# A change to a kernel

A Trainium2 kernel in raw Bass. Each change is traced through the code before it is run; then its result is given, and at the end why.

## The inputs

From the reference program:

~~~python
D_MODEL = 1024
BATCH = 1
SEQ = 256
DEPTH = 2
N_MIXERS = 2
N_MOBA = (DEPTH + 1) // 2
N_GDN = DEPTH // 2
MOBA_HEAD_DIM = 128
MOBA_HEADS = D_MODEL // MOBA_HEAD_DIM
MOBA_WIDTH = MOBA_HEADS * MOBA_HEAD_DIM
MOBA_BLOCK = 256
MOBA_TOP_K = 3
MOBA_Q_CHUNK = 64
MOBA_IN = 4 * MOBA_WIDTH
GDN_HEAD_DIM = 128
GDN_HEADS = D_MODEL // GDN_HEAD_DIM
GDN_WIDTH = GDN_HEADS * GDN_HEAD_DIM
GDN_CONV = 4
GDN_CHUNK = 64
GDN_IN = 4 * GDN_WIDTH + 2 * GDN_HEADS
DEEPNORM_ALPHA = (2.0 * DEPTH) ** 0.25
DEEPNORM_BETA = (8.0 * DEPTH) ** -0.25
LN_EPS = 1e-5
RMS_EPS = 1e-6
L2_EPS = 1e-6
ADA_INIT_SCALE = 0.1
NEG = -1e30
DEPTH_2 = 1
F32 = jnp.float32
EPS = 1e-6
MEM_LEN = 256
GRID_W = 64
CONV_W = 3
ML_HEADS = 4
ML_HEAD_DIM = 128
ML_WIDTH = ML_HEADS * ML_HEAD_DIM
ML_CHUNK = 64
NA_HEADS = 8
NA_HEAD_DIM = 64
NA_WIDTH = NA_HEADS * NA_HEAD_DIM
NA_WIN_ROWS_MAX = 8
NA_WIN_COLS = 16
XA_HEADS = 4
XA_HEAD_DIM = 128
XA_WIDTH = XA_HEADS * XA_HEAD_DIM
N_BRANCHES = 3
D_FF = 2816
def setup_inputs(seed=0):
    out = dict(first_inputs(seed))
    for name, value in second_inputs(seed + 1).items():
        if name != "x":
            out[name + "_2"] = value
    return out
def setup_inputs(seed=0):
    import zlib
    import numpy as np
    out = dict(_drawn_inputs(seed))
    spreads = {}
    factors = {'ln_g': 3.083,
     'gdn_norm_w': 25.836,
     'b_ml_igate_2': 64.0,
     'b_ml_conv_2': 21.582,
     'ml_norm_g_2': 19.131,
     'na_rpb_2': 28.637,
     'mem_norm_g_2': 8.0,
     'b_merge_gate_2': 8.0,
     'b_ffn_conv_2': 20.674,
     'ln_b': 4.091,
     'ffn_norm_g_2': 5.72}
    for name, (base, spread) in spreads.items():
        noise = np.random.default_rng([zlib.crc32(name.encode()), seed]).standard_normal(out[name].shape)
        drawn = base * np.exp(spread * noise) if base else spread * noise
        out[name] = __import__('jax').numpy.asarray(drawn.astype(out[name].dtype))
    for name, factor in factors.items():
        out[name] = (out[name] * factor).astype(out[name].dtype)
    return out
~~~

## The kernel

This version passes the check below. Parts that the changes do not touch are left out, as marked.

~~~python
from contextlib import ExitStack
import numpy as np
import concourse.bass as bass
from concourse import mybir
F32 = mybir.dt.float32
F32R = mybir.dt.float32r
ALU = mybir.AluOpType
ACT = mybir.ActivationFunctionType
X = mybir.AxisListType.X
P = 128
D = 1024
KT = D // P
S = 256
NEG = -1e30
DEPTH = 2
ALPHA = (2.0 * DEPTH) ** 0.25
LN_EPS = 1e-5
EPS = 1e-6
FF = 2816
FT = FF // P
UNIT = 8
GROUP = 4
PAIR = 2
# ... lines 24 to 29 left out
FIRST = {}
_n = 0
for _name, _count in STAGES:
    FIRST[_name] = _n
    _n += _count
UNITS = _n
# ... lines 36 to 41 stand in the diff
          ("a_log", 1), ("dt_bias", 1), ("b_ig", 1), ("b_fg", 1)]
PCOL = {}
_n = 0
for _name, _count in PARAMS:
    PCOL[_name] = _n
    _n += _count
NPARAM = _n
CONSTS = [("ident", P), ("fw", 3 * P), ("bw", 3 * P), ("neg", 3 * P), ("level", LEVELS * P), ("colmask", S),
          ("pick", 31)]
CCOL = {}
_n = 0
for _name, _count in CONSTS:
    CCOL[_name] = _n
    _n += _count
NCONST = _n
ML_ROWS = 36
# ... lines 58 to 61 left out
def _program(nc, io, ctx):
    def sb(name, shape, dt=F32):
        return ctx.enter_context(nc.sbuf_tensor(name, shape, dt))
    turns = {
# ... lines 66 to 70 left out
        ("_scores", "_logits", "_max", "_probs", "_turned_p", "_pt", "_pv", "_out"):
# ... lines 72 to 78 stand in the diff
    for kinds, order in turns.items():
        for kind in kinds:
            at = 0
# ... lines 82 to 85 left out
    def sem(name):
        name = shared.get(name, name)
        if name not in sems:
            sems[name] = ctx.enter_context(nc.semaphore(name))
        return sems[name]
    def after(name, n):
        return sem(name), n + start.get(name, 0)
# ... lines 93 to 95 left out
    in_hi = sb("in_hi", [P, FT, S], F32R)
    in_lo = sb("in_lo", [P, FT, S], F32R)
    x_t = sb("x_t", [P, KT, S])
    proj = sb("proj", [P, 32, S])
    params = sb("params", [P, NPARAM])
    consts = sb("consts", [P, NCONST])
    gdn_wg = sb("gdn_wg", [P, KT, 16])
    ml_wg = sb("ml_wg", [P, KT, 2 * ML_ROWS])
    cs = sb("cs", [P, KT])
    mod = sb("mod", [P, 2, 24])
    stat = sb("stat", [P, 2, S])
    ln_bias = sb("ln_bias", [P, 2, KT])
# ... lines 108 to 111 left out
    small = sb("small", [P, 2, 16])
    work = sb("work", [P, 5 * 1024])
    memkv = sb("memkv", [P, 8, S])
    mem_vnat = sb("mem_vnat", [P, 2, 4 * P])
    ps = ctx.enter_context(nc.psum_tensor("ps", [P, 8, 512], F32))
    def area(at, *shape, of=work):
        v = of[:, at:at + int(np.prod(shape))]
        return v.rearrange("p (a b) -> p a b", a=shape[0]) if len(shape) == 2 else v
    acc = area(0, 4, D)
# ... lines 121 to 129 stand in the diff
    eb = [area(2048, 4, S), area(1024, 4, S)]
    ml_vnat = area(0, 2, 4 * P)
    wsum = area(3584, 2, S)
    gsq = area(4096, 4, S)
    lsq = area(2048, 12, S)
    osq = [area(1024, 4, S), area(2048, 4, S)]
# ... lines 136 to 143 stand in the diff
    ident = consts[:, CCOL["ident"]:CCOL["ident"] + P]
    ones = consts[:, CCOL["fw"]:CCOL["fw"] + P]
# ... lines 146 to 148 left out
    def param(name, k=0, n=1, rows_=P):
        return params[0:rows_, PCOL[name] + k:PCOL[name] + k + n]
# ... lines 151 to 153 left out
    def half(bank, k):
        return ps[:, bank, k * S:(k + 1) * S]
    def flat(t):
        return t.rearrange("p a b -> p (a b)")
    loaded, hi_done, lo_done, unit_done, taken = (sem(n) for n in
        ("pair_loaded", "unit_hi", "unit_lo", "unit_multiplied", "bank_taken"))
    def all_taken(name, n=None):
        return GROUP + FIRST[name] + (COUNT[name] if n is None else n)
    block = ctx.enter_context(nc.Block())
# ... lines 163 to 172 stand in the diff
                sp.wait_ge(lo_done, at * RAW * PAIR + PAIR * (g - RAW + 1))
            sp.dma_start(raw[:, g % RAW, :], src).then_inc(sem(f"slot_in{g % RAW}"), 16)
            if i is not None or g >= 2:
                sp.wait_ge(sem(f"slot_in{(g - 2) % RAW}"), at * 16 + 16 * ((g - 2) // RAW + 1))
                sp.sem_inc(loaded, 1)
# ... lines 178 to 186 left out
        for g in range(8):
            load(g, io["ada"][g])
        with sp.Fori(0, 8) as i:
# ... lines 190 to 195 stand in the diff
            load_stage(name, 0, head)
# ... lines 197 to 206 left out
    def _(pe):
        def unit(u, tag=None, base=0):
            for n, (w, a) in enumerate(((w_hi, in_hi), (w_hi, in_lo), (w_lo, in_hi))):
                for k in range(UNIT):
                    if tag and n < 2:
                        pe.wait_ge(*after(f"{tag}_{('hi', 'lo')[n]}", k + 1))
# ... lines 213 to 226 stand in the diff
                pe.wait_ge(taken, FIRST[name] + n + 1)
                unit(n % GROUP, tag if n == 0 else None, base)
# ... lines 229 to 242 left out
        def transposes(src, tiles, banks, name, per_bank=2):
            for t in range(tiles):
                bank = banks[(t // 2) % len(banks)]
                if t % 2 == 0 and t // 2 >= len(banks):
                    pe.wait_ge(*after(f"{name}_natural", t // 2 - len(banks) + 1))
                for c in range(2):
                    mm = pe.transpose(ps[:, bank, (t % 2) * S + c * P:(t % 2) * S + (c + 1) * P],
                                      src[:, t, c * P:(c + 1) * P], ident)
# ... lines 251 to 263 stand in the diff
                mm.then_inc(sem(f"{name}_scores"), 1)
            scores(0)
            for h in range(heads):
# ... lines 267 to 271 left out
                if h >= 1:
                    pe.wait_ge(*after(f"{name}_pt", h))
# ... lines 274 to 283 stand in the diff
                for kt in range(2):
# ... lines 285 to 291 stand in the diff
                for n in range(KT):
                    mm = pe.matmul(ps[:, 7, c * KT + n:c * KT + n + 1], acc[:, c, n * P:(n + 1) * P], ones[:, 0:1],
                                   start=True, stop=True)
            mm.then_inc(sem(name), 1)
# ... lines 296 to 311 stand in the diff
        def sum_squares(tag):
# ... lines 313 to 496 left out
        for h in range(4):
# ... lines 498 to 509 left out
            mm.then_inc(sem("ml_turned_p"), 1)
# ... lines 511 to 517 stand in the diff
        transposes(proj[:, 24:28, :], 4, (4, 5), "na_v")
# ... lines 519 to 535 left out
        first = FIRST["branch"]
# ... lines 537 to 547 left out
        first = FIRST["ffn_down"]
        with pe.Fori(0, 2) as i:
            for u in range(12):
# ... lines 551 to 559 stand in the diff
    def _(act):
        act_in = [0]
        def link(ins):
            act_in[0] += 1
            ins.then_inc(sem("act_chain"), 1)
            act.wait_ge(*after("act_chain", act_in[0]))
        def high_part(r, u, i=None, stride=0):
# ... lines 567 to 570 left out
            else:
                act.wait_ge(loaded, i * (stride // PAIR) + (r // PAIR + 1))
                slot = (i * (stride // PAIR) + r // PAIR) % RAW
                src = raw[:, bass.ds(slot, 1), c].rearrange("p a b -> p (a b)")
            act.copy(w_hi[:, u, :], src).then_inc(hi_done, 1)
# ... lines 576 to 582 stand in the diff
            with act.Fori(first_group, first_group + groups) as i:
                for u in range(GROUP):
                    act.wait_ge(unit_done, i * GROUP + (first + u + 1))
                    evac(i, u)
                    high_part(LOADED[name] + STRIDE[name] + u, u, i, STRIDE[name])
        def plain(dst):
            def evac(i, u):
                act.copy(dst[:, bass.ds(i * GROUP + u, 1), :], ps[:, u:u + 1, 0:S]).then_inc(taken, 1)
            return evac
        def split(tag, tiles, src, ready, ready_at, base=0):
            for k in range(tiles):
                act.wait_ge(*after(ready, ready_at(k)))
                act.copy(in_hi[:, base + k, :], src(k)).then_inc(sem(f"{tag}_hi"), 1)
# ... lines 596 to 610 left out
        act.sem_inc(taken, GROUP)
        act.wait_ge(*after("params_in", 16))
        act.activation(cs[:], param("c", 0, 8), ACT.Silu).then_inc(sem("cs_ready"), 1)
        act.wait_ge(*after("cs_ready", 1))
# ... lines 615 to 621 stand in the diff
                act.copy(dst[:, :, 2 * g * P:2 * (g + 1) * P].rearrange("p c (t d) -> p t c d", t=2),
                         ps[:, banks[g % len(banks)], :].rearrange("p (t c d) -> p t c d", t=2, c=2)
                         ).then_inc(sem(f"{name}_natural"), 1)
        def attention(name, heads, finish, beside=None):
            for h in range(heads + 1):
# ... lines 627 to 633 stand in the diff
                if beside and h >= 1:
                    beside(2 * h - 1)
                if h >= 1:
                    finish(h - 1)
                if beside and h < heads:
                    beside(2 * h)
                if h < heads:
# ... lines 641 to 654 stand in the diff
        squares("ln0", x_t, "ln0_centred")
# ... lines 656 to 752 left out
        for n in range(KT):
# ... lines 754 to 768 left out
            if n in (5, 6):
                for k in range(4 * (n - 5), 4 * (n - 4)):
                    act.wait_ge(*after("mix_h", k + 1))
                    act.copy(in_hi[:, k, :], h_t[:, k, :]).then_inc(sem("in5_hi"), 1)
        natural("mem_v", 4, (4, 5), mem_vnat)
        act.wait_ge(*after("ml_pre", 2))
# ... lines 775 to 784 stand in the diff
# ... lines 785 to 788 left out
        act.activation(proj[:, 12:16, :], proj[:, 12:16, :], ACT.Sigmoid).then_inc(sem("ml_o"), 1)
# ... lines 790 to 799 left out
        for h in range(4):
            if h < 3:
                ml_exp(h + 1)
            for n in (20 + 3 * h, 21 + 3 * h):
                stream("w_in", n, proj[:, n, :])
# ... lines 805 to 811 stand in the diff
        natural("na_v", 4, (4, 5), vnat)
# ... lines 813 to 821 left out
        def gate(n):
            act.wait_ge(unit_done, FIRST["merge"] + n + 1)
            act.activation(proj[:, n, :], half(n % GROUP, 0), ACT.Identity, bias=param("merge_b", n)).then_inc(taken, 1)
            high("merge", n + GROUP)
        act.wait_ge(*after("in6m_lo", 4))
# ... lines 827 to 833 stand in the diff
        split("in7", KT, lambda k: h_t[:, k, :], "merged", lambda k: 9 + k // 2)
        root_table()
        for n in range(KT):
            high("w_out", n + GROUP)
            act.wait_ge(taken, all_taken("w_out", n + 1))
# ... lines 839 to 859 stand in the diff
                high("ffn_down", n + GROUP)
# ... lines 861 to 867 left out
    def _(dve):
        count = [0]
        def link(ins):
            count[0] += 1
            ins.then_inc(sem("dve_chain"), 1)
            dve.wait_ge(*after("dve_chain", count[0]))
        def unit_at(r, i=None, stride=0):
            c = slice((r % PAIR) * UNIT * P, (r % PAIR + 1) * UNIT * P)
            if i is None:
                return raw[:, (r // PAIR) % RAW, c]
            slot = (i * (stride // PAIR) + r // PAIR) % RAW
            return raw[:, bass.ds(slot, 1), c].rearrange("p a b -> p (a b)")
        def low_part(src, u):
# ... lines 881 to 887 stand in the diff
        def project(name, before=None, first_group=0, groups=None):
            groups = COUNT[name] // GROUP if groups is None else groups
            with dve.Fori(first_group, first_group + groups) as i:
                for u in range(GROUP):
                    if before:
                        before(i, u)
                    low_in_loop(name, i, u)
        def split(tag, tiles, src, base=0):
            for k in range(tiles):
                dve.wait_ge(*after(f"{tag}_hi", k + 1))
                dve.tensor_tensor(in_lo[:, base + k, :], src(k), in_hi[:, base + k, :].bitcast(F32), ALU.subtract
                                  ).then_inc(sem(f"{tag}_lo"), 1)
# ... lines 900 to 920 left out
        def modulation(at, chunks, name):
            flat_mod, one_plus = mod[:].rearrange("p a b -> p (a b)"), KT if at == 0 else 4 * KT
            dve.wait_ge(*after(name, 1))
            link(dve.tensor_tensor(flat_mod[:, KT * at:KT * (at + chunks)], ps[:, 7, 0:KT * chunks],
                                   param("ada_b", KT * at, KT * chunks), ALU.add))
            scale = flat_mod[:, one_plus:one_plus + KT]
            link(dve.tensor_scalar(scale, scale, 1.0, None, ALU.add))
        modulation(0, 2, "mod_first")
        dve.wait_ge(*after("x_in", 16))
        for k in range(KT):
            dve.tensor_scalar(h_t[:, k, :], x_t[:, k, :], mod[:, 0, 8 + k:9 + k], mod[:, 0, k:k + 1], ALU.mult, ALU.add
# ... lines 932 to 938 stand in the diff
                dve.wait_ge(lo_done, i * 8 + r)
                a = acc[:, bass.ds(i // 2, 1), :].rearrange("p a b -> p (a b)")
                dve.scalar_tensor_tensor(a, unit_at(r, i, 8), cs[:, bass.ds((i % 2) * GROUP + u, 1)], a,
# ... lines 942 to 952 stand in the diff
                    dve.wait_ge(*after(f"{name}_scores", h + 1))
                    if h >= 2:
# ... lines 955 to 961 stand in the diff
                if h < heads:
                    dve.wait_ge(*after(f"{name}_exp", 2 * h + 2))
# ... lines 964 to 970 stand in the diff
                if beside and h < heads:
                    beside(2 * h)
        def low_of(name, base, h, rows_):
            dve.wait_ge(*after(f"{name}_high", h + 1))
            p0 = rows_ * (h % 2) if rows_ == 64 else 0
            t = h // 2 if rows_ == 64 else h
            dve.tensor_tensor(in_lo[p0:p0 + rows_, base + t, :], ps[p0:p0 + rows_, 7, 0:S],
# ... lines 978 to 996 stand in the diff
            if gate is None:
                dve.tensor_tensor(x_t[:, n, :], x_t[:, n, :], y, ALU.add).then_inc(taken, 1)
            else:
                dve.scalar_tensor_tensor(x_t[:, n, :], y, gate, x_t[:, n, :], ALU.mult, ALU.add).then_inc(taken, 1)
# ... lines 1001 to 1011 left out
        def low_input(tag, k, src, base=0):
# ... lines 1013 to 1261 left out
                              ).then_inc(sem("ml_rms"), 1)
# ... lines 1263 to 1281 stand in the diff
                ins = dve.tensor_tensor(dst, gate, out, ALU.mult)
            else:
                ins = dve.tensor_tensor(gate, gate, out, ALU.mult)
            ins.then_inc(taken, 1)
# ... lines 1286 to 1302 left out
        for m in range(2):
            dve.memset(cin[m][:, 0:1], 0.0).then_inc(sem("edges"), 1)
# ... lines 1305 to 1329 stand in the diff
                residual("ffn_down", n // 3, unit=n)
# ... lines 1331 to 1336 left out
    def _(pool):
# ... lines 1338 to 1341 left out
        def total(tag, src, ready):
            for k in range(1, KT):
                pool.wait_ge(*ready(k))
                if k == 1:
                    ins = pool.tensor_tensor(stat[:, 0, :], src[:, 0, :], src[:, 1, :], ALU.add)
                else:
# ... lines 1348 to 1354 stand in the diff
            for p in range(2):
# ... lines 1356 to 1415 left out
    return np.ascontiguousarray(np.hstack([out[n] for n, _ in CONSTS]).astype(np.float32))
def _pairs(blocks):
    u = blocks.shape[0]
    return np.ascontiguousarray(blocks.reshape(u // PAIR, PAIR * UNIT, P, P).transpose(0, 2, 1, 3)
                                .reshape(u // PAIR, P, PAIR * UNIT * P))
def _by_output(w):
    n = w.shape[1] // P
    return w.reshape(KT, P, n, P).transpose(2, 0, 1, 3)
# ... lines 1424 to 1432 left out
def kernel(**inputs):
# ... lines 1434 to 1438 left out
    gdn = t["gdn_w_in"][0]
# ... lines 1440 to 1446 stand in the diff
    a["mem_kv"] = _pairs(_by_output(t["w_mem_kv_2"][0]))
# ... lines 1448 to 1460 left out
    gates = w_in[:, 2048:2064]
# ... lines 1462 to 1483 left out
    io = {n: nc.dram_tensor(f"in_{n}", v.shape, F32, kind="ExternalInput").ap() for n, v in a.items()}
# ... lines 1485 to 1489 left out
~~~

## The check

Each version is built for the chip and then run in the instruction-level simulator with its race detector on. The run must end, and the outputs must be finite and agree with the reference within bounds. A version can fail by a data race, a semaphore race, a deadlock, NaN or inf, wrong values, a read of memory that it has not written, or a refusal by the build. The simulator fills memory that was never written with NaN and refuses most reads of bytes that still belong to an earlier tile. The race detector takes semaphore waits and drains, with what follows from them, as order. Queue order serves between TensorE's matmuls and transposes, except in the row-tile case below; on another engine it does not order a compute instruction's write after an earlier compute instruction's read, whatever the distance. It also counts as data races, when nothing orders them, two engines on one PSUM bank and 32-partition quadrant, reads included; two matmuls from different row tiles of one tiling mode into one bank and quadrant; and two Pool instructions in which different Q7 cores both read or both write the same 16 partitions, the cores being counted from each operand's start partition. A wait on an engine's compute instruction covers its earlier compute instructions. Most reads of SBUF or PSUM bytes last written under another tensor's name are refused, padding included.

## Change 1, to the kernel above

~~~diff
--- before.py
+++ after.py
@@ -36,6 +36,8 @@
 LOADED = {n: 16 + f + (32 if f else 0) for n, f in FIRST.items()}
 STRIDE = {n: 8 if n == "moba_in" else 4 for n in FIRST}
 COUNT = dict(STAGES)
+def place(name, n):
+    return LOADED[name] + STRIDE[name] * (n // GROUP) + n % GROUP
 PARAMS = [("c", 8), ("ada_b", 48), ("ln_g", 16), ("ln_b", 16), ("gdn_conv", 96), ("gdn_norm", 1),
           ("ml_conv", 24), ("ml_conv_b", 8), ("ml_norm", 4), ("mix_norm", 8), ("mem_norm", 8),
           ("merge_b", 24), ("ffn_norm", 8), ("ffn_conv", 66), ("ffn_conv_b", 22), ("final_norm", 8),
@@ -72,7 +74,7 @@
             [("moba", 8), ("na", 8), ("xa", 4)],
         ("_exp",): [("moba", 16), ("na", 16), ("xa", 8)],
         ("_high",): [("na", 8), ("xa", 4)],
-        ("_turned", "_natural"): [("moba_v", 4), ("mem_v", 2), ("ml_v", 2), ("na_v", 2)],
+        ("_turned", "_natural"): [("moba_v", 8), ("mem_v", 2), ("ml_v", 2), ("na_v", 2)],
         ("_hi", "_lo"): [(f"in{n}", KT) for n in range(6)] + [("in6m", 4), ("in7", KT), ("in8", KT), ("in9", FT)],
     }
     shared, start = {}, {}
@@ -121,9 +123,8 @@
     sq = area(0, KT, S)
     h_t = area(2048, KT, S)
     vnat = area(0, 2, D)
-    lg = [area(2048, 2, S), area(2560, 2, S)]
-    pt = area(3072, 2, S)
-    gated = [area(3584, S), area(3840, S)]
+    lg = {n: [area(2048, 2, S), area(2560, 2, S)] for n in ("na", "xa")}
+    pt = {n: area(3072, 2, S) for n in ("ml", "na", "xa")}
     bias = [area(4096, 2, S), area(4608, 2, S)]
     cin = [area((S + 3) * u, S + 3) for u in range(GROUP)]
     fbuf = [area(2048 + 512 * u, 2, S) for u in range(2)]
@@ -136,8 +137,13 @@
     ctm, pm, lt, aqk = ([area(1024 * n + 512 * p, 4, P) for p in range(2)] for n in range(4))
     dec, kb = area(4096, 4, P), area(4608, 2, S)
     kv_flat = memkv[:].rearrange("p a b -> p (a b)")
+    vnat_flat = mem_vnat[:].rearrange("p a b -> p (a b)")
+    moba_vnat = area(0, 2, D, of=kv_flat)
+    lg["moba"] = [area(512 * n, 2, S, of=vnat_flat) for n in range(2)]
+    pt["moba"] = area(4096, 2, S)
+    gated = [area(4608, S), area(4864, S)]
     kdg, vb = ([area(1024 * n + 512 * p, 4, P, of=kv_flat) for p in range(2)] for n in range(2))
-    qg = area(0, 4, P, of=mem_vnat[:].rearrange("p a b -> p (a b)"))
+    qg = area(0, 4, P, of=vnat_flat)
     u0, wn, s1, v1 = area(4096, 4, P), area(4608, 4, P), ctm[0], ctm[1]
     def tri(base, gg):
         return proj[:, base + 2 * gg:base + 2 * gg + 2, :].rearrange("p a (c b) -> p (a c) b", c=2)
@@ -163,10 +169,9 @@
     @block.sync
     def _(sp):
         sp.dma_start(params[:], io["params"]).then_inc(sem("params_in"), 16)
-        sp.dma_start(consts[:], io["consts"]).then_inc(sem("consts_in"), 16)
+        early = CCOL["neg"]
+        sp.dma_start(consts[:, 0:early], io["consts"][:, 0:early]).then_inc(sem("consts_in"), 16)
         sp.dma_start(x_t[:], io["x_t"]).then_inc(sem("x_in"), 16)
-        sp.dma_start(gdn_wg[:], io["gdn_wg"]).then_inc(sem("gate_w_in"), 16)
-        sp.dma_start(ml_wg[:], io["ml_wg"]).then_inc(sem("gate_w_in"), 16)
         def load(g, src, i=None):
             at = 0 if i is None else i
             if i is not None or g >= RAW:
@@ -190,6 +195,9 @@
             for c in range(RAW):
                 src, first = (io["moba_in"], c) if c < 2 else (io["ada"], 6 + c)
                 load(8 + c, src[bass.ds(i * 2 + first, 1)].rearrange("a p n -> (a p) n"), i)
+        sp.dma_start(consts[:, early:], io["consts"][:, early:]).then_inc(sem("masks_in"), 16)
+        sp.dma_start(gdn_wg[:], io["gdn_wg"]).then_inc(sem("gate_w_in"), 16)
+        sp.dma_start(ml_wg[:], io["ml_wg"]).then_inc(sem("gate_w_in"), 16)
         for name, units in STAGES[1:]:
             pairs = units // PAIR
             head = -(LOADED[name] // PAIR) % RAW if pairs > 2 * RAW else 0
@@ -213,14 +221,14 @@
                     mm = pe.matmul(half(u, 0), w[:, u, k * P:(k + 1) * P], a[:, base + k, :],
                                    start=(n == 0 and k == 0), stop=(n == 2 and k == UNIT - 1))
             mm.then_inc(unit_done, 1)
-        def project(name, tag, first_group=0, groups=None):
+        def project(name, tag, first_group=0, groups=None, base=0):
             first = FIRST[name]
             groups = COUNT[name] // GROUP if groups is None else groups
             with pe.Fori(first_group, first_group + groups) as i:
                 for u in range(GROUP):
                     pe.wait_ge(lo_done, i * STRIDE[name] + (LOADED[name] + u + 1))
                     pe.wait_ge(taken, i * GROUP + (first + u + 1))
-                    unit(u, tag if u == 0 else None)
+                    unit(u, tag if u == 0 else None, base)
         def project_short(name, tag, base=0, between={}):
             for n in range(COUNT[name]):
                 pe.wait_ge(lo_done, LOADED[name] + n + 1)
@@ -251,13 +259,15 @@
                 if t % 2 == 1:
                     mm.then_inc(sem(f"{name}_turned"), 1)
         def stream(name, n):
-            pe.wait_ge(lo_done, LOADED[name] + n + 1)
+            pe.wait_ge(lo_done, place(name, n) + 1)
             pe.wait_ge(taken, FIRST[name] + n + 1)
             unit(n % GROUP)
         def attention(name, heads, q, k, v, beside=None):
             def scores(h):
                 if h >= 2:
                     pe.wait_ge(*after(f"{name}_logits", h - 1))
+                    if name == "moba":
+                        pe.wait_ge(*after("moba_v_natural", h))
                 for qt in range(2):
                     qh = q(h)
                     mm = pe.matmul(half(4 + h % 2, qt), qh[:, qt * P:(qt + 1) * P], k(h), start=True, stop=True)
@@ -274,10 +284,12 @@
                 for qt in range(2):
                     for kt in range(2):
                         mm = pe.transpose(ps[:, 6, kt * S + qt * P:kt * S + (qt + 1) * P],
-                                          lg[h % 2][:, qt, kt * P:(kt + 1) * P], ident)
+                                          lg[name][h % 2][:, qt, kt * P:(kt + 1) * P], ident)
                 mm.then_inc(sem(f"{name}_turned_p"), 1)
                 if beside:
                     beside(2 * h + 1)
+                if name == "moba":
+                    pe.wait_ge(*after("moba_v_natural", h + 1))
                 pe.wait_ge(*after(f"{name}_pt", h + 1))
                 if h >= 1:
                     pe.wait_ge(*after(f"{name}_out", h))
@@ -285,7 +297,7 @@
                     vh = v(h, kt)
                     m = vh.shape[-1]
                     p0 = 64 * (h % 2) if m == 64 else 0
-                    mm = pe.matmul(ps[p0:p0 + m, 7, 0:S], vh, pt[:, kt, :], start=(kt == 0), stop=(kt == 1))
+                    mm = pe.matmul(ps[p0:p0 + m, 7, 0:S], vh, pt[name][:, kt, :], start=(kt == 0), stop=(kt == 1))
                 mm.then_inc(sem(f"{name}_pv"), 1)
         def add_partitions(chunks, name):
             for c in range(chunks):
@@ -296,16 +308,28 @@
         pe.wait_ge(*after("consts_in", 16))
         pe.wait_ge(lo_done, 16)
         add_partitions(2, "mod_first")
-        project("moba_in", "in0")
+        project("moba_in", "in0", groups=6)
+        stream("moba_in", 24)
+        stream("moba_in", 25)
+        def turn_v(t, bank):
+            pe.wait_ge(taken, all_taken("moba_in", 25 + t))
+            for c in range(2):
+                mm = pe.transpose(ps[:, bank, c * P:(c + 1) * P], proj[:, 24 + t, c * P:(c + 1) * P], ident)
+            mm.then_inc(sem("moba_v_turned"), 1)
+        turn_v(0, 6)
+        pe.wait_ge(*after("moba_v_natural", 1))
+        def beside_moba(n):
+            h = n // 2
+            if n % 2 == 0 and h < 6:
+                stream("moba_in", 26 + h)
+            if n % 2 and h < 7:
+                turn_v(h + 1, 4 + h % 2)
+        attention("moba", 8, lambda h: proj[:, h, :], lambda h: proj[:, 8 + h, :],
+                  lambda h, kt: moba_vnat[:, kt, h * P:(h + 1) * P], beside=beside_moba)
         pe.wait_ge(lo_done, LOADED["moba_out"])
+        pe.wait_ge(*after("moba_out", 8))
         add_partitions(4, "mod_rest")
-        pe.wait_ge(taken, all_taken("moba_in"))
-        transposes(proj[:, 16:24, :], 8, (4, 5, 6), "moba_v")
-        pe.wait_ge(*after("moba_v_natural", 4))
-        pe.wait_ge(*after("mod_read", 1))
-        attention("moba", 8, lambda h: proj[:, h, :], lambda h: proj[:, 8 + h, :],
-                  lambda h, kt: vnat[:, kt, h * P:(h + 1) * P])
-        project("moba_out", "in1")
+        project("moba_out", "in1", base=8)
         def sum_total(bank, tag, name):
             pe.wait_ge(*after(f"{tag}_total", KT - 1))
             pe.matmul(half(bank, 0), ones, stat[:, 0, :], start=True, stop=True).then_inc(sem(name), 1)
@@ -511,7 +535,7 @@
             stream("w_in", 22 + 3 * h)
             pe.wait_ge(*after("ml_pt", h + 1))
             for kt in range(2):
-                mm = pe.matmul(half(7, 0), ml_vnat[:, kt, h * P:(h + 1) * P], pt[:, kt, :],
+                mm = pe.matmul(half(7, 0), ml_vnat[:, kt, h * P:(h + 1) * P], pt["ml"][:, kt, :],
                                start=(kt == 0), stop=(kt == 1))
             mm.then_inc(sem("ml_pv"), 1)
         pe.wait_ge(taken, all_taken("w_in"))
@@ -551,9 +575,9 @@
                 pe.wait_ge(lo_done, i * 12 + (LOADED["ffn_down"] + u + 1))
                 if u % 3 == 0:
                     pe.wait_ge(taken, i * 4 + (first + u // 3 + 1))
-                blocks = [(b, 8 * (u % 3) + b) for b in range(UNIT if u % 3 < 2 else FT - 2 * UNIT)]
+                blocks = [(b, (8 * (u % 3) + b + 8) % FT) for b in range(UNIT if u % 3 < 2 else FT - 2 * UNIT)]
                 if u < 3:
-                    pe.wait_ge(*after("in9_lo", blocks[-1][1] + 1))
+                    pe.wait_ge(*after("in9_lo", 8 * u + len(blocks)))
                 split_mm(ps[:, u // 3, 0:S], u % GROUP, blocks, u % 3 == 0, u % 3 == 2).then_inc(unit_done, 1)
         sum_total(5, "final", "final_sumsq")
     @block.scalar
@@ -576,7 +600,7 @@
         def high(name, n):
             if FIRST[name] + n >= GROUP:
                 act.wait_ge(unit_done, FIRST[name] + n - GROUP + 1)
-            high_part(LOADED[name] + n, n % GROUP)
+            high_part(place(name, n), n % GROUP)
         def project(name, evac, first_group=0, groups=None):
             first = FIRST[name]
             groups = COUNT[name] // GROUP if groups is None else groups
@@ -615,7 +639,11 @@
         for n in range(GROUP):
             high("moba_in", n)
         split("in0", KT, lambda k: h_t[:, k, :], "h0", lambda k: k + 1)
-        project("moba_in", plain(proj))
+        project("moba_in", plain(proj), groups=6)
+        def stream(name, n, dst):
+            act.wait_ge(unit_done, FIRST[name] + n + 1)
+            act.copy(dst, half(n % GROUP, 0)).then_inc(taken, 1)
+            high(name, n + GROUP)
         def natural(name, tiles, banks, dst):
             for g in range(tiles // 2):
                 act.wait_ge(*after(f"{name}_turned", g + 1))
@@ -627,7 +655,7 @@
                 if h < heads:
                     act.wait_ge(*after(f"{name}_max", h + 1))
                     for qt in range(2):
-                        act.activation(lg[h % 2][:, qt, :], lg[h % 2][:, qt, :], ACT.Exp,
+                        act.activation(lg[name][h % 2][:, qt, :], lg[name][h % 2][:, qt, :], ACT.Exp,
                                        bias=small[:, 0, 4 * (h % 2) + qt:4 * (h % 2) + qt + 1],
                                        accum_out=small[:, 0, 4 * (h % 2) + 2 + qt:4 * (h % 2) + 3 + qt]
                                        ).then_inc(sem(f"{name}_exp"), 1)
@@ -641,14 +669,26 @@
                     act.wait_ge(*after(f"{name}_turned_p", h + 1))
                     if h >= 1:
                         act.wait_ge(*after(f"{name}_pv", h))
-                    act.copy(flat(pt), ps[:, 6, :]).then_inc(sem(f"{name}_pt"), 1)
-        act.wait_ge(taken, all_taken("moba_in"))
-        act.activation(proj[:, 24:32, :], proj[:, 24:32, :], ACT.Silu).then_inc(sem("moba_z"), 1)
-        natural("moba_v", 8, (4, 5, 6), vnat)
+                    act.copy(flat(pt[name]), ps[:, 6, :]).then_inc(sem(f"{name}_pt"), 1)
+        act.wait_ge(taken, all_taken("moba_in", 24))
+        act.activation(proj[:, 16:24, :], proj[:, 16:24, :], ACT.Silu).then_inc(sem("moba_z"), 1)
+        stream("moba_in", 24, proj[:, 24, :])
+        stream("moba_in", 25, proj[:, 25, :])
+        def natural_v(t, bank):
+            act.wait_ge(*after("moba_v_turned", t + 1))
+            act.copy(moba_vnat[:, :, t * P:(t + 1) * P], half(bank, 0).rearrange("p (c d) -> p c d", c=2)
+                     ).then_inc(sem("moba_v_natural"), 1)
+        def beside_moba(n):
+            h = n // 2
+            if n % 2 == 0 and h < 6:
+                stream("moba_in", 26 + h, proj[:, 26 + h, :])
+            if n % 2 and h < 7:
+                natural_v(h + 1, 4 + h % 2)
+        natural_v(0, 6)
         def moba_finish(h):
             act.wait_ge(*after("moba_out", h + 1))
-            act.copy(in_hi[:, h, :], gated[h % 2]).then_inc(sem("in1_hi"), 1)
-        attention("moba", 8, moba_finish)
+            act.copy(in_hi[:, 8 + h, :], gated[h % 2]).then_inc(sem("in1_hi"), 1)
+        attention("moba", 8, moba_finish, beside=beside_moba)
         root_table()
         for n in range(KT):
             high("moba_out", n + GROUP)
@@ -775,10 +815,6 @@
         link(act.activation(rows[:, 2, :], rows[:, 1, :], ACT.Abs))
         link(act.activation(rows[:, 2, :], rows[:, 2, :], ACT.Exp, scale=-1.0))
         act.activation(rows[:, 2, :], rows[:, 2, :], ACT.Ln, bias=1.0).then_inc(sem("ml_ln"), 1)
-        def stream(name, n, dst):
-            act.wait_ge(unit_done, FIRST[name] + n + 1)
-            act.copy(dst, half(n % GROUP, 0)).then_inc(taken, 1)
-            high(name, n + GROUP)
         project("w_in", plain(proj), groups=4)
         act.wait_ge(taken, all_taken("w_in", 16))
         act.wait_ge(*after("ml_cols", 1))
@@ -805,7 +841,7 @@
             act.wait_ge(*after("ml_turned_p", h + 1))
             if h >= 1:
                 act.wait_ge(*after("ml_pv", h))
-            act.copy(flat(pt), ps[:, 7, :]).then_inc(sem("ml_pt"), 1)
+            act.copy(flat(pt["ml"]), ps[:, 7, :]).then_inc(sem("ml_pt"), 1)
             stream("w_in", 22 + 3 * h, proj[:, 22 + 3 * h, :])
             act.wait_ge(*after("ml_pv", h + 1))
             act.activation(gsq[:, h, :], half(7, 0), ACT.Square).then_inc(sem("ml_hsq"), 1)
@@ -827,7 +863,8 @@
         attention("na", 8, lambda h: high_of("na", 12, h, 64), beside=gate)
         attention("xa", 4, lambda h: high_of("xa", 16, h, P), beside=lambda n: gate(16 + n))
         act.wait_ge(taken, all_taken("merge"))
-        act.activation(proj[:, 0:24, :], proj[:, 0:24, :], ACT.Sigmoid).then_inc(sem("gates"), 1)
+        for b in range(3):
+            act.activation(proj[:, 8 * b:8 * b + 8, :], proj[:, 8 * b:8 * b + 8, :], ACT.Sigmoid).then_inc(sem("gates"), 1)
         act.wait_ge(taken, all_taken("merge"))
         for n in range(COUNT["branch"]):
             high("branch", n + GROUP)
@@ -839,21 +876,32 @@
             square("ffn", x_t, n)
         root("ffn", EPS)
         split("in8", KT, lambda k: h_t[:, k, :], "ffn_h", lambda k: k + 1)
-        first = FIRST["ffn_up"]
-        with act.Fori(0, COUNT["ffn_up"] // GROUP) as i:
+        def ffn(i, base):
+            first = FIRST["ffn_up"] + GROUP * base
             for m in range(2):
                 act.wait_ge(unit_done, i * GROUP + (first + 2 * m + 1))
-                act.wait_ge(*after("ffn_pair_free", i * 2 + (m + 1)))
+                act.wait_ge(*after("ffn_pair_free", i * 2 + (2 * base + m + 1)))
                 act.copy(cin[m][:, 1:1 + S], ps[:, 2 * m, 0:S]).then_inc(taken, 1)
                 act.wait_ge(unit_done, i * GROUP + (first + 2 * m + 2))
                 act.copy(fbuf[m][:, 1, :], ps[:, 2 * m + 1, 0:S]).then_inc(taken, 1)
                 for u in (2 * m, 2 * m + 1):
-                    high_part(LOADED["ffn_up"] + GROUP + u, u, i, GROUP)
-                act.wait_ge(*after("ffn_conv", i * 6 + (3 * m + 3)))
+                    high_part(LOADED["ffn_up"] + GROUP * (base + 1) + u, u, i, GROUP)
+                if base:
+                    act.wait_ge(*after("ffn_pair_free", i * 2 + (3 + m)))
+                    act.copy(in_hi[:, bass.ds(i * 2 + (8 + m), 1), :], proj[:, bass.ds(i * 2 + m, 1), :]
+                             ).then_inc(sem("in9_hi"), 1)
+                act.wait_ge(*after("ffn_conv", i * 6 + (6 * base + 3 * m + 3)))
                 act.activation(fbuf[m][:, 0, :], fbuf[m][:, 0, :], ACT.Gelu_apprx_tanh,
-                               bias=params[:, bass.ds(i * 2 + (PCOL["ffn_conv_b"] + m), 1)]).then_inc(sem("ffn_gelu"), 1)
-        act.wait_ge(unit_done, first + COUNT["ffn_up"])
-        split("in9", FT, lambda k: proj[:, k, :], "ffn_pair_free", lambda k: 2 + k + 1)
+                               bias=params[:, bass.ds(i * 2 + (PCOL["ffn_conv_b"] + 2 * base + m), 1)]
+                               ).then_inc(sem("ffn_gelu"), 1)
+        with act.Fori(0, 4) as i:
+            ffn(i, 0)
+        with act.Fori(0, 7) as i:
+            ffn(i, 4)
+        act.wait_ge(unit_done, FIRST["ffn_down"])
+        for k in range(14, FT):
+            act.wait_ge(*after("ffn_pair_free", 2 + k + 1))
+            act.copy(in_hi[:, k - 14, :], proj[:, k, :]).then_inc(sem("in9_hi"), 1)
         first = FIRST["ffn_down"]
         for n in range(COUNT["ffn_down"]):
             if first + n + GROUP < UNITS:
@@ -881,7 +929,7 @@
             dve.tensor_tensor(w_lo[:, u, :], src, w_hi[:, u, :].bitcast(F32), ALU.subtract).then_inc(lo_done, 1)
         def low(name, n):
             dve.wait_ge(hi_done, FIRST[name] + n + 1)
-            low_part(unit_at(LOADED[name] + n), n % GROUP)
+            low_part(unit_at(place(name, n)), n % GROUP)
         def low_in_loop(name, i, u):
             dve.wait_ge(hi_done, i * GROUP + (FIRST[name] + u + GROUP + 1))
             low_part(unit_at(LOADED[name] + STRIDE[name] + u, i, STRIDE[name]), u)
@@ -932,7 +980,7 @@
                               ).then_inc(sem("h0"), 1)
         split("in0", KT, h_tile)
         dve.wait_ge(*after("acc_zero", 1))
-        with dve.Fori(0, 8) as i:
+        with dve.Fori(0, 6) as i:
             for u in range(GROUP):
                 r = LOADED["moba_in"] + GROUP + u
                 dve.wait_ge(loaded, i * (8 // PAIR) + (r // PAIR + 1))
@@ -942,11 +990,13 @@
                                          ALU.mult, ALU.add).then_inc(lo_done, 1)
             for u in range(GROUP):
                 low_in_loop("moba_in", i, u)
-        modulation(2, 4, "mod_rest")
-        dve.sem_inc(sem("mod_read"), 1)
-        link(dve.tensor_tensor(ln_bias[:, 0, :], param("ln_b", 0, KT), mod[:, 1, 8:16], ALU.mult))
-        link(dve.tensor_tensor(ln_bias[:, 0, :], ln_bias[:, 0, :], mod[:, 1, 0:8], ALU.add))
-        link(dve.tensor_scalar(ln_bias[:, 1, :], param("ln_b", 0, KT), ALPHA, None, ALU.mult))
+        def add_modulation(g, u):
+            r = LOADED["moba_in"] + 8 * g + GROUP + u
+            k = (g % 2) * GROUP + u
+            dve.wait_ge(loaded, r // PAIR + 1)
+            dve.wait_ge(lo_done, r)
+            dve.scalar_tensor_tensor(acc[:, g // 2, :], unit_at(r), cs[:, k:k + 1], acc[:, g // 2, :],
+                                     ALU.mult, ALU.add).then_inc(lo_done, 1)
         def attention(name, heads, logits, finish, beside=None):
             for h in range(heads + 1):
                 if h < heads:
@@ -955,7 +1005,7 @@
                         dve.wait_ge(*after(f"{name}_turned_p", h - 1))
                     logits(h)
                     dve.wait_ge(*after(f"{name}_logits", h + 1))
-                    dve.tensor_reduce(small[:, 0, 4 * (h % 2):4 * (h % 2) + 2], lg[h % 2], X, ALU.max, negate=True
+                    dve.tensor_reduce(small[:, 0, 4 * (h % 2):4 * (h % 2) + 2], lg[name][h % 2], X, ALU.max, negate=True
                                       ).then_inc(sem(f"{name}_max"), 1)
                 if beside and h >= 1:
                     beside(2 * h - 1)
@@ -964,7 +1014,7 @@
                     a = small[:, 0, 4 * (h % 2) + 2:4 * (h % 2) + 4]
                     link(dve.reciprocal(a, a))
                     for qt in range(2):
-                        ins = dve.tensor_scalar(lg[h % 2][:, qt, :], lg[h % 2][:, qt, :], a[:, qt:qt + 1], None, ALU.mult)
+                        ins = dve.tensor_scalar(lg[name][h % 2][:, qt, :], lg[name][h % 2][:, qt, :], a[:, qt:qt + 1], None, ALU.mult)
                     ins.then_inc(sem(f"{name}_probs"), 1)
                 if h >= 1:
                     finish(h - 1)
@@ -978,19 +1028,39 @@
                               in_hi[p0:p0 + rows_, base + t, :].bitcast(F32), ALU.subtract).then_inc(sem(f"{name}_out"), 1)
         def moba_logits(h):
             for qt in range(2):
-                ins = dve.scalar_tensor_tensor(lg[h % 2][:, qt, :], half(4 + h % 2, qt), float(P) ** -0.5,
+                ins = dve.scalar_tensor_tensor(lg["moba"][h % 2][:, qt, :], half(4 + h % 2, qt), float(P) ** -0.5,
                                                strip("neg", qt), ALU.mult, ALU.add)
             ins.then_inc(sem("moba_logits"), 1)
         def moba_finish(h):
             dve.wait_ge(*after("moba_pv", h + 1))
             if h >= 2:
                 dve.wait_ge(*after("in1_hi", h - 1))
-            dve.tensor_tensor(gated[h % 2], half(7, 0), proj[:, 24 + h, :], ALU.mult).then_inc(sem("moba_out"), 1)
+            dve.tensor_tensor(gated[h % 2], half(7, 0), proj[:, 16 + h, :], ALU.mult).then_inc(sem("moba_out"), 1)
             dve.wait_ge(*after("in1_hi", h + 1))
-            dve.tensor_tensor(in_lo[:, h, :], gated[h % 2], in_hi[:, h, :].bitcast(F32), ALU.subtract
+            dve.tensor_tensor(in_lo[:, 8 + h, :], gated[h % 2], in_hi[:, 8 + h, :].bitcast(F32), ALU.subtract
                               ).then_inc(sem("in1_lo"), 1)
         dve.wait_ge(*after("moba_z", 1))
-        attention("moba", 8, moba_logits, moba_finish)
+        for u in range(GROUP):
+            add_modulation(6, u)
+        low("moba_in", 28)
+        low("moba_in", 29)
+        def beside_moba(n):
+            h = n // 2
+            if n % 2 == 0:
+                if h < 2:
+                    low("moba_in", 30 + h)
+                if 1 <= h < 5:
+                    add_modulation(7, h - 1)
+                if h >= 5:
+                    low("moba_in", 27 + h)
+                if h == 7:
+                    low("moba_in", 35)
+        dve.wait_ge(*after("masks_in", 16))
+        attention("moba", 8, moba_logits, moba_finish, beside=beside_moba)
+        modulation(2, 4, "mod_rest")
+        link(dve.tensor_tensor(ln_bias[:, 0, :], param("ln_b", 0, KT), mod[:, 1, 8:16], ALU.mult))
+        link(dve.tensor_tensor(ln_bias[:, 0, :], ln_bias[:, 0, :], mod[:, 1, 0:8], ALU.add))
+        link(dve.tensor_scalar(ln_bias[:, 1, :], param("ln_b", 0, KT), ALPHA, None, ALU.mult))
         def residual(name, n, gate=None, unit=None):
             y = half(n % GROUP, 0)
             dve.wait_ge(unit_done, FIRST[name] + (n if unit is None else unit) + 1)
@@ -1263,19 +1333,19 @@
         split("in6m", 4, lambda k: proj[:, k, :], base=8)
         def na_logits(h):
             dve.wait_ge(*after("na_bias", h + 1))
-            dve.scalar_tensor_tensor(flat(lg[h % 2]), ps[:, 4 + h % 2, :], 64.0 ** -0.5, flat(bias[h % 2]),
+            dve.scalar_tensor_tensor(flat(lg["na"][h % 2]), ps[:, 4 + h % 2, :], 64.0 ** -0.5, flat(bias[h % 2]),
                                      ALU.mult, ALU.add).then_inc(sem("na_logits"), 1)
         def xa_logits(h):
-            dve.tensor_scalar(flat(lg[h % 2]), ps[:, 4 + h % 2, :], float(P) ** -0.5, None, ALU.mult
+            dve.tensor_scalar(flat(lg["xa"][h % 2]), ps[:, 4 + h % 2, :], float(P) ** -0.5, None, ALU.mult
                               ).then_inc(sem("xa_logits"), 1)
         attention("na", 8, na_logits, lambda h: low_of("na", 12, h, 64), beside=lambda n: low("merge", n + GROUP))
         attention("xa", 4, xa_logits, lambda h: low_of("xa", 16, h, P), beside=lambda n: low("merge", 16 + n + GROUP))
-        dve.wait_ge(*after("gates", 1))
         first = FIRST["branch"]
         for n in range(COUNT["branch"]):
             b, u = divmod(n, GROUP)
             dve.wait_ge(unit_done, first + n + 1)
             out = ps[:, u, :].rearrange("p (a b) -> p a b", a=2)
+            dve.wait_ge(*after("gates", b + 1))
             gate = proj[:, 8 * b + 2 * u:8 * b + 2 * u + 2, :]
             dst = h_t[:, 2 * u:2 * u + 2, :]
             if b == 0:
@@ -1305,25 +1375,38 @@
             dve.memset(cin[m][:, 1 + S:2 + S], 0.0).then_inc(sem("edges"), 1)
         dve.wait_ge(*after("edges", GROUP + 4))
         dve.sem_inc(sem("ffn_pair_free"), 2)
-        first = FIRST["ffn_up"]
-        with dve.Fori(0, COUNT["ffn_up"] // GROUP) as i:
+        def ffn(i, base):
+            first = FIRST["ffn_up"] + GROUP * base
             for m in range(2):
                 dve.wait_ge(taken, i * GROUP + (GROUP + first + 2 * m + 1))
                 conved = fbuf[m][:, 0, :]
                 def tap(t):
-                    return params[:, bass.ds(i * 2 + (PCOL["ffn_conv"] + FT * t + m), 1)]
+                    return params[:, bass.ds(i * 2 + (PCOL["ffn_conv"] + FT * t + 2 * base + m), 1)]
                 dve.tensor_scalar(conved, cin[m][:, 0:S], tap(0), None, ALU.mult).then_inc(sem("ffn_conv"), 1)
                 for t in (1, 2):
-                    dve.wait_ge(*after("ffn_conv", i * 6 + (3 * m + t)))
+                    dve.wait_ge(*after("ffn_conv", i * 6 + (6 * base + 3 * m + t)))
                     dve.scalar_tensor_tensor(conved, cin[m][:, t:t + S], tap(t), conved, ALU.mult, ALU.add
                                              ).then_inc(sem("ffn_conv"), 1)
                 for u in (2 * m, 2 * m + 1):
-                    low_in_loop("ffn_up", i, u)
-                dve.wait_ge(*after("ffn_gelu", i * 2 + (m + 1)))
+                    dve.wait_ge(hi_done, i * GROUP + (first + u + GROUP + 1))
+                    low_part(unit_at(LOADED["ffn_up"] + GROUP * (base + 1) + u, i, GROUP), u)
+                if base:
+                    dve.wait_ge(*after("in9_hi", i * 2 + (m + 1)))
+                    at = bass.ds(i * 2 + (8 + m), 1)
+                    dve.tensor_tensor(in_lo[:, at, :], proj[:, bass.ds(i * 2 + m, 1), :], in_hi[:, at, :].bitcast(F32),
+                                      ALU.subtract).then_inc(sem("in9_lo"), 1)
+                dve.wait_ge(*after("ffn_gelu", i * 2 + (2 * base + m + 1)))
                 dve.wait_ge(taken, i * GROUP + (GROUP + first + 2 * m + 2))
-                dve.tensor_tensor(proj[:, bass.ds(i * 2 + m, 1), :], fbuf[m][:, 0:1, :], fbuf[m][:, 1:2, :], ALU.mult
-                                  ).then_inc(sem("ffn_pair_free"), 1)
-        split("in9", FT, lambda k: proj[:, k, :])
+                dve.tensor_tensor(proj[:, bass.ds(i * 2 + (2 * base + m), 1), :], fbuf[m][:, 0:1, :], fbuf[m][:, 1:2, :],
+                                  ALU.mult).then_inc(sem("ffn_pair_free"), 1)
+        with dve.Fori(0, 4) as i:
+            ffn(i, 0)
+        with dve.Fori(0, 7) as i:
+            ffn(i, 4)
+        for k in range(14, FT):
+            dve.wait_ge(*after("in9_hi", k + 1))
+            dve.tensor_tensor(in_lo[:, k - 14, :], proj[:, k, :], in_hi[:, k - 14, :].bitcast(F32), ALU.subtract
+                              ).then_inc(sem("in9_lo"), 1)
         first = FIRST["ffn_down"]
         for n in range(COUNT["ffn_down"]):
             if n % 3 == 2:
@@ -1348,7 +1431,7 @@
                     pool.wait_ge(*after(f"{tag}_total", k - 1))
                     ins = pool.tensor_tensor(stat[:, 0, :], stat[:, 0, :], src[:, k, :], ALU.add)
                 ins.then_inc(sem(f"{tag}_total"), 1)
-        pool.wait_ge(*after("consts_in", 16))
+        pool.wait_ge(*after("masks_in", 16))
         total("ln0", x_t, lambda k: (taken, all_taken("moba_out", k + 1)))
         pool.wait_ge(*after("gdn_unit", 8))
         for sg in range(2):
@@ -1440,7 +1523,8 @@
     a["ada"] = np.ascontiguousarray(t["ada_w"].reshape(2, KT, P, 3, D).transpose(0, 3, 1, 2, 4)
                                     .reshape(ADA // PAIR, PAIR, P, D).transpose(0, 2, 1, 3)
                                     .reshape(ADA // PAIR, P, PAIR * D))
-    a["moba_in"] = _pairs(_by_output(t["moba_w_in"][0]))
+    moba = t["moba_w_in"][0]
+    a["moba_in"] = _pairs(_by_output(np.concatenate([moba[:, :2048], moba[:, 3072:], moba[:, 2048:3072]], 1)))
     a["moba_out"] = _pairs(_by_output(t["moba_w_out"][0]))
     a["gdn_in"] = _pairs(_by_output(gdn[:, :4096]))
     a["gdn_out"] = _pairs(_by_output(t["gdn_w_out"][0]))
~~~

### Trace

1. Inventory, in diff order.
- `place()` is added; the `_turned`/`_natural` count for moba_v goes from 4 to 8.
- `lg` and `pt` become dicts. Moba's copies go to `mem_vnat` and work[4096:4608], `gated` to work[4608:5120], and V to `memkv`.
- SP splits the consts load (`consts_in`, `masks_in`) and moves `gdn_wg`/`ml_wg` behind the loop.
- PE `project` takes `base`. Moba runs 6 looped groups, then streams units 24 and 25, then units 26..31 beside the attention, with `turn_v` in banks 6, 4 and 5. `mod_rest` moves behind the attention.
- PE ffn_down reads rotated slots.
- ACT has the same streams, `natural_v`, three `gates` increments and a split ffn loop. DVE mirrors this.
- Pool waits on `masks_in`. The host reorders moba's columns.

2. Weight positions. `place("moba_in", n)` = 16+8(n//4)+n%4: 24→64, 28→72, 31→75, 32→80. `LOADED["moba_out"]` is 16+32+32 = 80, so n=32..35 are moba_out's first four, as the old last trip gave. For stride-4 stages `place` equals LOADED+n.

3. `lo_done` order on DVE.
- Six trips end at 16+4+48 = 68.
- `add_modulation(6,u)` has r=68..71 and waits `lo_done >= r`, which gives 72. Lows 28 and 29 give 74.
- Beside h=0, low 30 gives 75. At h=1, low 31 (76) comes before `add_modulation(7,0)` with r=76, giving 77. h=2..4 give 78, 79, 80.
- h=5 and 6 do lows 32 and 33; h=7 does 34 and 35, ending at 84. Every increment matches its place.

4. Can `loaded` starve this? The SP loop has four pairs per trip (two moba_in, two ada), so RAW is 4. Load g waits for lo_done 2(g-3), and `loaded` reaches g-1 after it.
- ACT high 28 (pair 36) needs loaded 37, so g=38 and lo_done 70. The add_modulation(6) steps supply it without ACT.
- High 30 needs g=39, 72: present.
- `add_modulation(7,0)` (pair 38) needs g=40, 74: present. u=2 (pair 39) needs g=41, 76: present.
- High 32 (pair 40), at ACT h=2, needs g=42, 78. DVE supplies it at beside(4) of h=2, after finish(1), whose `in1_hi` ACT gives before its stream 28.
- High 34 (pair 41), at ACT h=4, needs g=43, 80: DVE beside(8) at h=4, after finish(3), again ahead on ACT. No cycle.

5. `masks_in`: the DMA is issued after load 39, hence at lo_done 72. DVE waits for it only after reaching 74. `strip("neg")` is read after that wait. Pool waits directly. PE's early `ident` and `ones` lie below `CCOL["neg"]`. PE and ACT work after the moba logits inherits the order. The waiters on `gate_w_in` are not printed; its name and total increment are unchanged.

6. PE stream waits. Stream 24 needs lo_done 65 and taken 25; 68 and 28 are reached. Stream 28 (h=2) needs 73 and taken 29; stream 31 (h=5) needs 76, from DVE h=1. ACT evacuates 26+h at its own h. `low` waits for `hi_done` n+1, and ACT's `high` waited for unit n-4, so `w_hi`/`w_lo` slots are free.

7. Banks 4 and 5. `turn_v(h+1, 4+h%2)` follows the transposes of `lg` for head h, whose input is DVE's probs, so logits(h) has left that bank. The lines holding the probs wait are left out.
- The next writer there, scores(h+2), waits for `moba_v_natural` h+2, exactly the count after tile h+1 is copied. h=0: turn tile 1 in bank 4, scores(2) waits 2. h=5: tile 6 in bank 5, scores(7) waits 7.
- Bank 6: `turn_v(0, 6)` is followed by a wait for natural 1. No bank has two engines.

8. Progress through V. turn_v(h+1) waits for taken 4+26+h, that is unit 25+h. Unit 25 is evacuated before the attention; unit 31 (h=6) at ACT h=5. PE pv(h) waits for natural h+1, which ACT does at iteration h after exp(h), independent of pv(h). At PE h=7, tile 7 comes from beside(13). ACT n=15 has h=7 and does nothing. Turned and natural total 8, as the table says.

9. Storage. `acc` covers work 0..4095, live through `mod_rest`. pt is 4096..4607 and gated 4608..5119, ending exactly at 5120. `moba_vnat` needs 2048 columns and memkv has 8*256; two lg need 1024 and mem_vnat has 1024. Tile h of V is written by ACT before pv(h). Later kdg, vb and qg writes follow moba_out's units, after PE's reads.

10. Does writing in1 disturb in0, still being read by streams? in1 goes to slots 8..15 while units read 0..7, and `unit(..., base)` with base=8 reads 8..15. The permutation puts z at 16..23 (Silu and gating use 16+h) and V at 24..31 (`24 + t`). These agree.

11. `mod_rest` and bank 7. PE waits for lo_done 80 (all ada adds) and moba_out 8 (DVE has left bank 7). With `mod_read` gone, the next bank 7 user must follow DVE's read. sum_total for ln0 depends on DVE residuals issued after `modulation(2, 4, ...)`, and a wait on them covers that read. acc's reuse by `sq` waits on `ln0_centred`, after modulation too.

12. FFN loop. base=4, i=0: first is +16, weights at LOADED+20, conv counts from 24, gelu 8+m+1, taps at 8+m. i=6: weights at LOADED+44, ffn_down's first four.
- in9: tile k=2i+m goes to slot 8+k, for k=0..13, after pair_free k+3 (two seeds plus k+1).
- DVE waits in9_hi k+1. ACT issues that copy before its conv wait, so nothing cycles.
- k=14..21 go to slots 0..7 after `unit_done` reaches FIRST["ffn_down"], so in8 readers are done.
- PE's (k+8)%22 maps 0→8, 13→21, 14→0, 21→7. Its in9_lo waits 8, 16, 22 match k order.
- Shared `_hi`/`_lo` keep one incrementing engine each, so in8 waits repeated in later trips are merely already met.

13. Gates: three Sigmoids cover 0..7, 8..15 and 16..23. DVE reads block b after `gates` b+1, before writing `h_t` over the old lg/pt. That write also follows a branch unit.

14. Operand rules: the new dynamic slices are [P,1,S] on both sides. ACT reads PSUM halves and writes SBUF; Pool gets no PSUM operand. VectorE has at most one PSUM input each time. The fp32 transposes use fp32 `ident`.

15. Weighing. No fault appears on the printed lines. The riskiest access is `turn_v` writing a scores bank, closed by `pe.wait_ge(*after("moba_v_natural", h))` in `scores`. The raw ring's tight supply at high 32 and 34 also closes. Remaining doubt lies in unprinted users of `lg`, `pt` or consts. The forecast is a pass.

Verdict before the run: it passes the check (chance of passing: 86 in 100).

### Result

The version passed the check.

## Why change 1 passed

A near version failed with a data race:

~~~text
RaceCondition: Single-core race (core 0)
WRITE(in_hi) without proper synchronization with prior op READ(in_hi) which is PE instruction #697, but this WRITE is only synchronized with PE instructions through #678.
Prior Instruction I-854 :  PE Matmult out=[dt.float32@ps_set+1536:[[4096, 128], [1, 256]]] in=[dt.float32r@in_hi_set:[[5632, 128], [1, 256]], dt.float32r@w_lo_set+3072:[[4096, 128], [1, 128]]] start_tensor_calc=False stop_tensor_calc=False tile_size=(128, 128) tile_position=(0, 0) 
Current Instruction I-5270 : ACT TensorCopy wait:S[turn_out]>=1 out=[dt.float32r@in_hi_set:[[5632, 128], [1, 256]]] in=[dt.float32@work_set+3584:[[5120, 128], [1, 256]]]  update:S[turn_hi]++1
~~~

From that version to this one (the hunks that bear on the fault; 14 others are left out):

~~~diff
--- before.py
+++ after.py
@@ -218,5 +222,5 @@
                                    start=(n == 0 and k == 0), stop=(n == 2 and k == UNIT - 1))
             mm.then_inc(unit_done, 1)
-        def project(name, tag, first_group=0, groups=None):
+        def project(name, tag, first_group=0, groups=None, base=0):
             first = FIRST[name]
             groups = COUNT[name] // GROUP if groups is None else groups
@@ -225,5 +229,5 @@
                     pe.wait_ge(lo_done, i * STRIDE[name] + (LOADED[name] + u + 1))
                     pe.wait_ge(taken, i * GROUP + (first + u + 1))
-                    unit(u, tag if u == 0 else None)
+                    unit(u, tag if u == 0 else None, base)
         def project_short(name, tag, base=0, between={}):
             for n in range(COUNT[name]):
@@ -322,9 +326,9 @@
                 turn_v(h + 1, 4 + h % 2)
         attention("moba", 8, lambda h: proj[:, h, :], lambda h: proj[:, 8 + h, :],
-                  lambda h, kt: vnat[:, kt, h * P:(h + 1) * P], beside=beside_moba)
+                  lambda h, kt: moba_vnat[:, kt, h * P:(h + 1) * P], beside=beside_moba)
         pe.wait_ge(lo_done, LOADED["moba_out"])
         pe.wait_ge(*after("moba_out", 8))
         add_partitions(4, "mod_rest")
-        project("moba_out", "in1")
+        project("moba_out", "in1", base=8)
         def sum_total(bank, tag, name):
             pe.wait_ge(*after(f"{tag}_total", KT - 1))
@@ -684,5 +688,5 @@
         def moba_finish(h):
             act.wait_ge(*after("moba_out", h + 1))
-            act.copy(in_hi[:, h, :], gated[h % 2]).then_inc(sem("in1_hi"), 1)
+            act.copy(in_hi[:, 8 + h, :], gated[h % 2]).then_inc(sem("in1_hi"), 1)
         attention("moba", 8, moba_finish, beside=beside_moba)
         root_table()
@@ -1034,5 +1038,5 @@
             dve.tensor_tensor(gated[h % 2], half(7, 0), proj[:, 16 + h, :], ALU.mult).then_inc(sem("moba_out"), 1)
             dve.wait_ge(*after("in1_hi", h + 1))
-            dve.tensor_tensor(in_lo[:, h, :], gated[h % 2], in_hi[:, h, :].bitcast(F32), ALU.subtract
+            dve.tensor_tensor(in_lo[:, 8 + h, :], gated[h % 2], in_hi[:, 8 + h, :].bitcast(F32), ALU.subtract
                               ).then_inc(sem("in1_lo"), 1)
         dve.wait_ge(*after("moba_z", 1))
~~~

The easiest place to break is `in_hi`. Moba units 26 to 31 now run inside the attention, and `stream` calls `unit(n % GROUP)` with base 0, so they read slots 0..7. In the same span `moba_finish` writes the attention result. Here ACT writes `in_hi[:, 8 + h, :]`, DVE writes `in_lo[:, 8 + h, :]`, and moba_out reads them through `project("moba_out", "in1", base=8)`, so the two sets of slots are disjoint.

The near version wrote `in_hi[:, h, :]`. Its message names ACT writing slot 0 from work+3584, which was `gated[0]`, after a wait for value 1. The prior read is a PE matmul of slot 0 with `w_lo` slot 3 into bank 3, likely unit 27. The wait orders PE only through #678, and the read is #697. Since `moba_out` 1 follows only pv(0), nothing makes later units finish before that write. The deciding rule is in the check: a write needs a wait that covers earlier reads on another engine.

Change 1 also moves V, `lg`, `pt` and `gated` out of work[0:4096], where `acc` now lives until `mod_rest`. It places `add_modulation(7, h - 1)` at heads 1 to 4, so DVE brings `lo_done` to the 78 that high 32 needs at head 2. One head later, that order would appear to deadlock there.

On a chip. No chip run of this version is shown, and a pass in the simulator leaves that open.

The trace in hindsight. The forecast was right. Step 10 decided it: in1 in slots 8..15 while units read 0..7, with `base=8` for moba_out. Step 9 closed the move away from `acc`, and step 4 the pair supply; its 78 and 80 for highs 32 and 34 recount correctly. The last step named `turn_v` in a scores bank as riskiest, while the near run broke at the slots of step 10. Step 7 rested partly on the left-out probs wait, and the place of `scores(h + 1)` is also left out. The pass settles, for the simulator, the doubt about unprinted users of `lg`, `pt` and consts.

To carry over. When units of one projection are moved beside a later stage, check that the stage's output goes to slots those units do not read, in both the high and low buffers, and that the next reader uses the new base. Check too that the scratch of that stage misses any accumulator that now lives longer.
